# A change to a kernel

A Trainium2 kernel in raw Bass for eight cores. Each change is traced through the code before it is run; then its result is given, and at the end why.

## The inputs

From the reference program:

~~~python
D_MODEL = 1024
BATCH = 4
SEQ = 8192
DEPTH = 1
CHUNK = 64
MIX_WIDTH = D_MODEL
CONV_WIDTH = D_MODEL // 2
CONV_HEADS = 8
CONV_K = 31
GMLP_WIDTH = D_MODEL // 2
GMLP_HEADS = 8
GMLP_HEAD_DIM = GMLP_WIDTH // GMLP_HEADS
GMLP_CHUNK = 2 * CHUNK
IN_WIDTH = 2 * CONV_WIDTH + 2 * GMLP_WIDTH
D_FF = 2816
FFN_CONV_K = 3
NORM_EPS = 1e-6
LN_EPS = 1e-5
kernel_name = "hybrid_conformer_gmlp_convffn_block"
def setup_inputs(seed: int = 0) -> dict:
    key = jax.random.key(seed)
    ks = jax.random.split(key, 24)
    f32 = jnp.float32
    nrm = lambda k, s, scale: jax.random.normal(k, s, f32) * scale
    L = DEPTH
    return {
        "x": jax.random.normal(ks[0], (BATCH, SEQ, D_MODEL), f32),
        "mix_norm_g": 1.0 + nrm(ks[1], (L, D_MODEL), 0.02),
        "w_in": nrm(ks[2], (L, D_MODEL, IN_WIDTH), D_MODEL ** -0.5),
        "b_in": nrm(ks[3], (L, IN_WIDTH), 0.02),
        "conv_a_w": nrm(ks[4], (L, CONV_K, CONV_WIDTH), CONV_K ** -0.5),
        "conv_a_b": nrm(ks[5], (L, CONV_WIDTH), 0.02),
        "ln_a_g": 1.0 + nrm(ks[6], (L, CONV_WIDTH), 0.02),
        "ln_a_b": nrm(ks[7], (L, CONV_WIDTH), 0.02),
        "ln_b_g": 1.0 + nrm(ks[8], (L, GMLP_WIDTH), 0.02),
        "ln_b_b": nrm(ks[9], (L, GMLP_WIDTH), 0.02),
        "w_spatial": nrm(ks[10], (L, GMLP_HEADS, GMLP_CHUNK, GMLP_CHUNK), GMLP_CHUNK ** -0.5),
        "b_spatial": 1.0 + nrm(ks[11], (L, GMLP_HEADS, GMLP_CHUNK), 0.02),
        "w_out": nrm(ks[12], (L, MIX_WIDTH, D_MODEL), MIX_WIDTH ** -0.5),
        "ffn_norm_g": 1.0 + nrm(ks[13], (L, D_MODEL), 0.02),
        "w_up": nrm(ks[14], (L, D_MODEL, 2 * D_FF), D_MODEL ** -0.5),
        "conv_f_w": nrm(ks[15], (L, FFN_CONV_K, 2 * D_FF), FFN_CONV_K ** -0.5),
        "conv_f_b": nrm(ks[16], (L, 2 * D_FF), 0.02),
        "w_down": nrm(ks[17], (L, D_FF, D_MODEL), D_FF ** -0.5),
        "final_norm_g": 1.0 + nrm(ks[18], (D_MODEL,), 0.02),
    }
~~~

## The kernel

This version passes the check below. Parts that the changes do not touch are left out, as marked.

~~~python
import numpy as np
from contextlib import ExitStack
import concourse.bass as bass
import concourse.mybir as mybir
from concourse.bass_utils import run_bass_kernel_spmd
F32 = mybir.dt.float32
BF16 = mybir.dt.bfloat16
AF = mybir.ActivationFunctionType
ALU = mybir.AluOpType
NCORES = 8
D = 1024
SEQ = 8192
TOK = 4096
HALO = 128
TT = 512
NT = TOK // TT
DFF = 2816
NFC = DFF // 128
KD = D // 128
RMS_EPS = 1e-6
LN_EPS = 1e-5
NSLOT = 4
# ... lines 23 to 26 left out
C_BIN = 24
C_CB = 36
C_LAG = 40
C_LAB = 44
C_CFW = 48
# ... lines 32 to 42 stand in the diff
def tile_len(ti):
# ... lines 44 to 81 stand in the diff
        return stage[2]
    if stage[0] == "invv":
        return 3
    if stage[0] == "up":
        return 6 + stage[2]
# ... lines 87 to 89 left out
def bank_plan(order):
# ... lines 91 to 94 left out
    def take(label, hold=False):
        for _ in range(8):
            b = state["next"]
            state["next"] = (b + 1) % 8
            if b not in held:
                if hold:
                    held.add(b)
                count[b] += 1
                plan[label] = (b, count[b])
                return
        raise RuntimeError("all banks are held")
    for stage in order:
        kind = stage[0]
        if kind == "bsp":
# ... lines 109 to 115 stand in the diff
                take(stage + (e,))
        elif kind == "invv":
            for s in range(tile_len(stage[1]) // 128):
                take(stage + (s,))
        elif kind == "sp":
            for ch in range(4):
                take(stage + (ch,))
        elif kind == "conv":
            take(stage)
        elif kind == "st2":
# ... lines 126 to 139 left out
        elif kind == "dn":
            _, ti, sw, gi = stage
# ... lines 142 to 158 left out
def build_nc():
    nc = bass.Bass("TRN2", target_bir_lowering=False)
    dt = nc.dram_tensor
    xT = dt("xT", [D, HALO + TOK], F32, kind="ExternalInput").ap()
    w_in = dt("w_in", [D, 2048], F32, kind="ExternalInput").ap()
    w_out = dt("w_out", [D, D], F32, kind="ExternalInput").ap()
    w_up = dt("w_up", [D, 2 * DFF], F32, kind="ExternalInput").ap()
    w_down = dt("w_down", [DFF, D], F32, kind="ExternalInput").ap()
    vecs_d = dt("vecs", [128, NV], F32, kind="ExternalInput").ap()
    tiles_d = dt("tiles", [128, 2, 512], F32, kind="ExternalInput").ap()
# ... lines 169 to 174 stand in the diff
    xT_v = xT.rearrange("(k p) t -> p k t", p=128)
    outT_v = outT.rearrange("(k p) t -> p k t", p=128)
    w_in_v = w_in.rearrange("(k p) e -> p k e", p=128)
    w_out_v = w_out.rearrange("(k p) e -> p k e", p=128)
    w_up_v = w_up.rearrange("(k p) e -> p k e", p=128)
    w_dn_v = w_down.rearrange("(c p) e -> p c e", p=128)
    order = stage_order()
    plan = bank_plan(order)
    norm_no = {s[1:]: m for m, s in enumerate(x for x in order if x[0] == "sq")}
    uses = [s for s in order if unit_of(s) is not None]
    use_no = {s: n for n, s in enumerate(uses)}
# ... lines 186 to 190 left out
    for n, s in enumerate(uses):
        u, slot = unit_of(s), n % NSLOT
        if first_use[u] == n:
            cast_total[slot] += 64 if 6 <= u < 17 else 16
            keep_total[slot] += 16
            filled.append(cast_total[slot])
        else:
            load_total[slot] += 16
            filled.append(load_total[slot])
        kept.append(keep_total[slot])
# ... lines 201 to 207 stand in the diff
        o_done = [sem(f"o_done{k}") for k in range(KD)]
        full = [sem(f"ps_full{b}") for b in range(8)]
        free = [sem(f"ps_free{b}") for b in range(8)]
        p_zero = sem("p_zero")
        d_const = sem("d_const")
        d_wsm = sem("d_wsm")
        d_lbb = sem("d_lbb")
        d_diag = sem("d_diag")
        s_shift = sem("s_shift")
        a_sq = sem("a_sq")
        a_rstd = sem("a_rstd")
        d_y = sem("d_y")
        d_yh = sem("d_yh")
        a_gv = sem("a_gv")
        d_bn = sem("d_bn")
        a_rsb = sem("a_rsb")
        d_vln = sem("d_vln")
        d_sgu = sem("d_sgu")
        d_cev = sem("d_cev")
        d_var = sem("d_var")
        a_ra = sem("a_ra")
        d_lna = sem("d_lna")
        a_silu = sem("a_silu")
        a_up = sem("a_up")
        d_hist = sem("d_hist")
        d_v0 = sem("d_v0")
        p_add = sem("p_add")
# ... lines 235 to 244 stand in the diff
        a = sb("a", [128, 4, 31 + TT], BF16)
        ash = sb("ash", [128, 16, TT + 28], BF16)
        cu = sb("cu", [128, 4, TT], F32)
        vt = sb("vt", [128, 4, 512], F32)
        vln = sb("vln", [128, 4, 512], BF16)
        lbb = [vln[:, i, :] for i in range(2)]
        lbv = vt[:, 2, :]
# ... lines 252 to 260 stand in the diff
        bbuf = [sb(f"bb{i}", [128, TT], F32) for i in range(2)]
        ed = [sb(f"ed{i}", [128, NFC, 2, 2], F32) for i in range(2)]
# ... lines 263 to 272 stand in the diff
        bst = sb("bst", [128, 4, 6], F32)
        bag = sb("bag", [128, 4, 2], F32)
        rsb = sb("rsb", [128, 4], F32)
        psb = [es.enter_context(nc.psum_tensor(f"ps{i}", [128, 512], F32)) for i in range(8)]
        block = es.enter_context(nc.Block())
        vcol = lambda c: vecs[:, c:c + 1]
        bank = lambda label: psb[plan[label][0]]
        full_of = lambda label: (full[plan[label][0]], plan[label][1])
        free_of = lambda label: (free[plan[label][0]], plan[label][1])
        fsem = lambda label: full[plan[label][0]]
        rsem = lambda label: free[plan[label][0]]
        slot_w = lambda n: ring[n % NSLOT][:].rearrange("p (k e) -> p k e", k=KD)
# ... lines 285 to 292 stand in the diff
            if u < 4:
                return [(rv, w_in_v[:, :, IN_COLS[u]:IN_COLS[u] + 512])]
            if u < 6:
                return [(rv, w_out_v[:, :, (u - 4) * 512:(u - 3) * 512])]
            if u < 17:
                pairs = []
                for pr in range(2):
                    c0 = (2 * (u - 6) + pr) * 128
                    pairs.append((rv[:, :, 2 * pr * 128:(2 * pr + 1) * 128], w_up_v[:, :, c0:c0 + 128]))
                    pairs.append((rv[:, :, (2 * pr + 1) * 128:(2 * pr + 2) * 128], w_up_v[:, :, DFF + c0:DFF + c0 + 128]))
                return pairs
            sw, gi = divmod(u - 17, 3)
            f0, n = DN_GROUPS[gi]
# ... lines 306 to 313 left out
        dn_read = sem("dn_read")
        @block.tensor
        def _(pe):
# ... lines 317 to 323 left out
            for stage in order:
# ... lines 325 to 328 left out
                if kind == "bsp":
                    pe.wait_ge(d_lbb, 2)
                    pe.wait_ge(d_wsm, 8)
# ... lines 332 to 339 left out
                elif kind == "stat":
                    _, which, ti = stage
# ... lines 342 to 345 left out
                    pe.wait_ge(a_sq, m * KD + KD)
                    group(stage, [(onesm[:], mx[:, k, 0:T]) for k in range(KD)], bank(stage)[:, 0:T])
                elif kind == "in":
                    _, ti, u = stage
                    T = tile_len(ti)
                    w = slot_w(n)
                    if u == 0:
                        pe.wait_ge(d_y, norm_no["g1", ti] * KD + KD)
# ... lines 354 to 361 left out
                elif kind == "sp":
# ... lines 363 to 365 left out
                    for ch in range(4):
# ... lines 367 to 369 left out
                        for s in range(nsub):
                            for hh in range(2):
                                c0 = ch * 128 + hh * 64
# ... lines 373 to 375 left out
                elif kind == "conv":
                    _, ti, ch = stage
                    T = tile_len(ti)
                    if ti == 0:
                        pe.wait_ge(d_diag, 1)
# ... lines 381 to 389 left out
                elif kind == "st2":
                    ti = stage[1]
                    T = tile_len(ti)
                    for ch in range(4):
                        pe.wait_ge(*free_of(("conv", ti, ch)))
                    group(("mean", ti), [(ones5[:], y1[:, ch, 0:T]) for ch in range(4)], bank(("mean", ti))[:, 0:T])
                    group(("msq", ti), [(ones5[:], y1[:, 4 + ch, 0:T]) for ch in range(4)], bank(("msq", ti))[:, 0:T])
                elif kind == "out":
                    _, ti, u = stage
# ... lines 399 to 405 left out
                elif kind == "up":
                    _, ti, j = stage
                    w = slot_w(n)
                    if j == 0:
                        pe.wait_ge(d_y, norm_no["g2", ti] * KD + KD)
                        if ti == 1:
                            pe.wait_ge(d_yh, 1)
                    for pr in range(2):
# ... lines 414 to 418 left out
                        if ti == 1:
                            b, use = plan[("yh", jj)]
                            if use > 1:
                                pe.wait_ge(free[b], use - 1)
                            for v, wf in ((0, wg), (1, wv)):
                                for k in range(KD):
                                    mm = pe.matmul(psb[b][:, 2 * v:2 * v + 2], wf(k), yh[:, k, :], start=k == 0, stop=k == KD - 1)
                            mm.then_inc(full[b], 1)
                elif kind == "dn":
                    _, ti, sw, gi = stage
                    f0, cnt = DN_GROUPS[gi]
# ... lines 430 to 437 stand in the diff
                            pe.wait_ge(free[b], use - 1)
                        for c in range(cnt):
                            mm = pe.matmul(psb[b][:, :], rv[:, c, i * 128:(i + 1) * 128], g[:, f0 + c, :],
                                           start=f0 + c == 0, stop=f0 + c == NFC - 1)
                        if gi == 2 and i < 3:
                            mm.then_inc(full[b], 1)
                    if gi < 2:
# ... lines 445 to 448 left out
        def _(act):
            def gate_tail(ti, jj):
                ag = acc[set_of(ti, jj)][0]
                act.wait_ge(p_add, up_no(ti, jj) + 1)
                act.activation(out=ag[:, 2:TT], in_=ag[:, 2:TT], func=AF.Silu).then_inc(a_gate, 1)
            for stage in order:
                kind = stage[0]
                if kind == "sq":
                    _, which, ti = stage
                    T = tile_len(ti)
                    m = norm_no[which, ti]
                    if m > 0:
# ... lines 461 to 468 stand in the diff
                        if which == "g2":
# ... lines 470 to 483 stand in the diff
                    act.activation(out=st_r[:, 0:T], in_=bank(label)[:, 0:T], func=AF.Ln, bias=vcol(C_EPSR),
                                   scale=1.0).then_inc(rsem(label), 1)
                    act.wait_ge(*free_of(label))
                    act.activation(out=st_r[:, 0:T], in_=st_r[:, 0:T], func=AF.Exp, scale=-0.5).then_inc(a_rstd, 1)
                elif kind == "in" and stage[2] in (0, 2):
                    _, ti, u = stage
                    T = tile_len(ti)
                    for e in range(4):
# ... lines 492 to 499 stand in the diff
                            act.wait_ge(*free_of(("in", ti, 1, e)))
                            act.activation(out=cu[:, e, 0:T], in_=bank(label)[:, 0:T], func=AF.Gelu,
                                           bias=vcol(C_BIN + 8 + e), scale=1.0).then_inc(rsem(label), 1)
                elif kind == "invv":
                    ti = stage[1]
                    for s in range(tile_len(ti) // 128):
                        act.wait_ge(*free_of(stage + (s,)))
                        act.activation(out=vt[:, s, :], in_=vt[:, s, :], func=AF.Gelu).then_inc(a_gv, 1)
                elif kind == "vln":
# ... lines 509 to 517 left out
                elif kind == "conv":
                    _, ti, ch = stage
                    T = tile_len(ti)
                    act.wait_ge(*full_of(stage))
                    act.wait_ge(d_sgu, ti * 4 + ch + 1)
                    src = bank(stage)[:, 0:T]
# ... lines 524 to 527 left out
                elif kind == "lna":
                    ti = stage[1]
                    T = tile_len(ti)
                    act.wait_ge(*free_of(("msq", ti)))
                    if ti > 0:
                        act.wait_ge(d_lna, 8 * ti)
                    act.activation(out=st_ra[:, 0:T], in_=st_t[:, 0:T], func=AF.Ln, bias=vcol(C_EPSL), scale=1.0).then_inc(a_ra, 1)
                    act.wait_ge(a_ra, 2 * ti + 1)
                    act.activation(out=st_ra[:, 0:T], in_=st_ra[:, 0:T], func=AF.Exp, scale=-0.5).then_inc(a_ra, 1)
                    for ch in range(4):
                        act.wait_ge(d_lna, 8 * ti + 2 * ch + 2)
                        act.activation(out=mx[:, ch, 0:T], in_=cu[:, ch, 0:T], func=AF.Silu, bias=vcol(C_LAB + ch),
                                       scale=vcol(C_LAG + ch)).then_inc(a_silu, 1)
                elif kind == "up":
                    _, ti, j = stage
                    for jj in (2 * j, 2 * j + 1):
                        no = up_no(ti, jj)
                        ag, av = acc[set_of(ti, jj)]
                        gate, val = ("gate", ti, jj), ("val", ti, jj)
                        if ti == 1:
                            act.wait_ge(*full_of(("yh", jj)))
                            act.activation(out=hist[:, jj, :, 0:2], in_=bank(("yh", jj))[:, 0:4].rearrange("p (a b) -> p a b", a=2),
                                           func=AF.Identity, bias=0.0, scale=vcol(C_HM)).then_inc(rsem(("yh", jj)), 1)
                        act.wait_ge(*full_of(gate))
                        if no >= 2:
                            act.wait_ge(p_add, no - 1)
                        if no >= NSET:
                            act.wait_ge(p_g, no - NSET + 1)
                        act.activation(out=ag[:, 2:TT], in_=bank(gate)[:, 2:TT], func=AF.Identity,
                                       bias=vcol(C_CFB + jj), scale=vcol(C_CFW + 88 + jj))
                        act.activation(out=bbuf[jj % 2][:, 2:TT], in_=bank(gate)[:, 1:TT - 1], func=AF.Identity, bias=0.0,
                                       scale=vcol(C_CFW + 44 + jj)).then_inc(a_up, 1)
                        act.wait_ge(*full_of(val))
                        act.activation(out=av[:, 2:TT], in_=bank(val)[:, 2:TT], func=AF.Identity,
                                       bias=vcol(C_CFB + NFC + jj), scale=vcol(C_CFW + 88 + NFC + jj)).then_inc(a_up, 1)
                        if jj > 0:
                            gate_tail(ti, jj - 1)
# ... lines 565 to 580 stand in the diff
                    dve.tensor_copy(out=lbb[0], in_=lbv).then_inc(d_lbb, 1)
                    dve.wait_ge(d_lbb, 1)
                    dve.tensor_tensor(out=lbb[1], in0=lbv, in1=lbb[0], op=ALU.subtract).then_inc(d_lbb, 1)
                    dve.wait_ge(*full_of(stage))
# ... lines 585 to 610 stand in the diff
                elif kind == "in" and stage[2] == 1:
                    ti = stage[1]
                    T = tile_len(ti)
                    if ti == 0:
                        dve.wait_ge(p_zero, 1)
                    if ti > 0:
                        dve.wait_ge(d_cev, ti)
                    for e in range(4):
                        label = stage + (e,)
                        dve.wait_ge(*free_of(("in", ti, 0, e)))
                        dve.wait_ge(*full_of(label))
                        dve.scalar_tensor_tensor(out=a[:, e, 30:30 + T], in0=bank(label)[:, 0:T], scalar=vcol(C_BIN + e),
                                                 in1=cu[:, e, 0:T], op0=ALU.add, op1=ALU.mult).then_inc(rsem(label), 1)
                elif kind == "invv":
                    ti = stage[1]
                    for s in range(tile_len(ti) // 128):
# ... lines 627 to 634 stand in the diff
                        dve.wait_ge(d_bn, 2 * no + 1)
                        dve.bn_aggr(out=bag[:, s, :], in_=bst[:, s, :]).then_inc(d_bn, 1)
                elif kind == "vln":
                    ti = stage[1]
                    dve.wait_ge(a_rsb, 2 * ti + 2)
                    for s in range(tile_len(ti) // 128):
                        dve.tensor_scalar(out=vln[:, s, :], in0=vt[:, s, :], scalar1=bag[:, s, 0:1], scalar2=rsb[:, s:s + 1],
                                          op0=ALU.subtract, op1=ALU.mult).then_inc(d_vln, 1)
                elif kind == "sp":
# ... lines 644 to 646 left out
                    for ch in range(4):
                        label = stage + (ch,)
                        dve.wait_ge(*full_of(label))
                        if ch == 0:
                            dve.wait_ge(*free_of(("bsp",)))
                        else:
                            dve.wait_ge(d_sgu, ti * 4 + ch)
                        dve.scalar_tensor_tensor(out=st_t[:, 0:T].rearrange("p (s t) -> p s t", t=128),
# ... lines 655 to 657 left out
                                                 op0=ALU.mult, op1=ALU.add).then_inc(rsem(label), 1)
                        dve.wait_ge(*free_of(label))
                        dve.wait_ge(*free_of(("in", ti, 2, ch)))
                        dve.tensor_tensor(out=mx[:, 4 + ch, 0:T], in0=st_t[:, 0:T], in1=cu[:, ch, 0:T], op=ALU.mult).then_inc(d_sgu, 1)
                elif kind == "cev":
# ... lines 663 to 665 left out
                    dve.tensor_scalar(out=a[:, :, 0:30], in0=a[:, :, T:T + 30], scalar1=vcol(C_HM if ti == 0 else C_ONE),
                                      scalar2=None, op0=ALU.mult).then_inc(d_cev, 1)
                elif kind == "lna":
# ... lines 669 to 671 left out
                    dve.wait_ge(*full_of(mean))
                    dve.tensor_copy(out=st_mu[:, 0:T], in_=bank(mean)[:, 0:T]).then_inc(rsem(mean), 1)
                    dve.wait_ge(*free_of(mean))
                    dve.tensor_tensor(out=st_t[:, 0:T], in0=st_mu[:, 0:T], in1=st_mu[:, 0:T], op=ALU.mult).then_inc(d_var, 1)
                    dve.wait_ge(d_var, ti + 1)
                    dve.wait_ge(*full_of(msq))
                    dve.tensor_tensor(out=st_t[:, 0:T], in0=bank(msq)[:, 0:T], in1=st_t[:, 0:T], op=ALU.subtract).then_inc(rsem(msq), 1)
                    for ch in range(4):
                        dve.wait_ge(*free_of(("conv", ti, ch)))
                        dve.tensor_tensor(out=cu[:, ch, 0:T], in0=cu[:, ch, 0:T], in1=st_mu[:, 0:T], op=ALU.subtract).then_inc(d_lna, 1)
                        dve.wait_ge(d_lna, 8 * ti + 2 * ch + 1)
                        dve.wait_ge(a_ra, 2 * ti + 2)
                        dve.tensor_tensor(out=cu[:, ch, 0:T], in0=cu[:, ch, 0:T], in1=st_ra[:, 0:T], op=ALU.mult).then_inc(d_lna, 1)
                elif kind == "out":
                    _, ti, u = stage
# ... lines 687 to 693 stand in the diff
                    _, ti, j = stage
                    for jj in (2 * j, 2 * j + 1):
                        no = up_no(ti, jj)
                        h0 = 4 * (ti - 1)
                        ag, av = acc[set_of(ti, jj)]
                        gate, val = ("gate", ti, jj), ("val", ti, jj)
                        gp, vp = bank(gate), bank(val)
                        ends = lambda p: p[:, 0:TT].rearrange("p (a b) -> p a b", b=2)[:, 0:TT // 2:TT // 2 - 1, :]
                        kept_cols = lambda v: hist[:, jj, v, h0 + 2:h0 + 6].rearrange("p (a b) -> p a b", b=2)
                        dve.wait_ge(a_up, 2 * no + 1)
                        dve.tensor_copy(out=kept_cols(0), in_=ends(gp)).then_inc(d_hist, 1)
                        dve.scalar_tensor_tensor(out=ag[:, 2:TT], in0=gp[:, 0:TT - 2], scalar=vcol(C_CFW + jj), in1=ag[:, 2:TT],
                                                 op0=ALU.mult, op1=ALU.add).then_inc(rsem(gate), 1)
                        dve.wait_ge(a_up, 2 * no + 2)
                        dve.tensor_copy(out=kept_cols(1), in_=ends(vp)).then_inc(d_hist, 1)
                        dve.scalar_tensor_tensor(out=av[:, 2:TT], in0=vp[:, 0:TT - 2], scalar=vcol(C_CFW + NFC + jj), in1=av[:, 2:TT],
                                                 op0=ALU.mult, op1=ALU.add).then_inc(d_v0, 1)
                        dve.wait_ge(d_v0, no + 1)
# ... lines 712 to 744 stand in the diff
        @block.gpsimd
        def _(pool):
            def gate_mul(ti, jj):
                ag, av = acc[set_of(ti, jj)]
                pool.wait_ge(a_gate, up_no(ti, jj) + 1)
                pool.wait_ge(*free_of(("val", ti, jj)))
                if jj == 0 and ti > 1:
                    pool.wait_ge(*full_of(("dn", ti - 1, 7)))
                pool.tensor_tensor(out=g[:, jj, 2:TT], in0=ag[:, 2:TT], in1=av[:, 2:TT], op=ALU.mult).then_inc(p_g, 1)
            pool.memset(a[:], 0.0).then_inc(p_zero, 1)
            loaded = 0
            for stage in order:
                kind = stage[0]
                n = use_no.get(stage)
                while n is not None and loaded < min(n + NSLOT, len(uses)):
                    u = unit_of(uses[loaded])
                    if first_use[u] == loaded:
# ... lines 762 to 764 left out
                        for dst, src in load_pairs(u, loaded % NSLOT):
                            pool.dma_start(out=dst, in_=src).then_inc(w_cast[loaded % NSLOT], 16)
                    loaded += 1
                if kind == "up":
                    _, ti, j = stage
                    for jj in (2 * j, 2 * j + 1):
                        ag = acc[set_of(ti, jj)][0]
                        pool.wait_ge(*free_of(("gate", ti, jj)))
                        pool.tensor_tensor(out=ag[:, 2:TT], in0=ag[:, 2:TT], in1=bbuf[jj % 2][:, 2:TT], op=ALU.add).then_inc(p_add, 1)
                        if jj > 0:
                            gate_mul(ti, jj - 1)
                        if jj == NFC - 1:
                            gate_mul(ti, jj)
# ... lines 778 to 784 stand in the diff
                kind = stage[0]
                n = use_no.get(stage)
                while n is not None and loaded < min(n + NSLOT, len(uses)):
                    u = unit_of(uses[loaded])
                    slot = loaded % NSLOT
                    if first_use[u] == loaded:
                        sp.wait_ge(w_cast[slot], filled[loaded])
                        sp.dma_start(out=scr[u], in_=ring[slot][:]).then_inc(w_kept[slot], 16)
                    else:
                        sp.wait_ge(*unit_read(loaded - NSLOT))
                        if kept[loaded - NSLOT]:
                            sp.wait_ge(w_kept[slot], kept[loaded - NSLOT])
                        sp.wait_ge(w_kept[first_use[u] % NSLOT], kept[first_use[u]])
                        sp.dma_start(out=ring[slot][:], in_=scr[u]).then_inc(w_full[slot], 16)
                    loaded += 1
                if kind == "shift":
                    ti = stage[1]
                    T = tile_len(ti)
                    if ti == 0:
                        sp.wait_ge(p_zero, 1)
                    else:
                        sp.wait_ge(d_cev, ti)
                        sp.wait_ge(*full_of(("conv", ti - 1, 3)))
                    for e in range(4):
                        sp.wait_ge(*free_of(("in", ti, 1, e)))
                    by_chunk = ash[:].rearrange("p (c j) w -> p c j w", j=4)
                    for r in range(4):
                        for j in range(4):
# ... lines 813 to 833 stand in the diff
def _host_inputs(x, mix_norm_g, w_in, b_in, conv_a_w, conv_a_b, ln_a_g, ln_a_b, ln_b_g, ln_b_b,
                 w_spatial, b_spatial, w_out, ffn_norm_g, w_up, conv_f_w, conv_f_b, w_down, final_norm_g):
    f = lambda v: np.asarray(v, dtype=np.float32)
    x = f(x)
    col = lambda v, n: f(v).reshape(n, 128).T
    vecs = np.zeros((128, NV), np.float32)
    vecs[:, C_G1:C_G1 + 8] = col(mix_norm_g[0], 8)
    vecs[:, C_G2:C_G2 + 8] = col(ffn_norm_g[0], 8)
    vecs[:, C_G3:C_G3 + 8] = col(final_norm_g, 8)
    vecs[:, C_BIN:C_BIN + 12] = col(f(b_in[0])[:1536], 12)
    vecs[:, C_CB:C_CB + 4] = col(conv_a_b[0], 4)
    vecs[:, C_LAG:C_LAG + 4] = col(ln_a_g[0], 4)
    vecs[:, C_LAB:C_LAB + 4] = col(ln_a_b[0], 4)
    cfw = f(conv_f_w[0])
    for tap in range(3):
        vecs[:, C_CFW + tap * 44:C_CFW + (tap + 1) * 44] = col(cfw[tap], 44)
    vecs[:, C_CFB:C_CFB + 44] = col(conv_f_b[0], 44)
    vecs[:, C_LBG:C_LBG + 4] = col(ln_b_g[0], 4)
    vecs[:, C_ONE] = 1.0
    vecs[:, C_EPSR] = RMS_EPS
    vecs[:, C_EPSL] = LN_EPS
# ... lines 855 to 861 stand in the diff
    wsT = np.ascontiguousarray(f(w_spatial[0]).transpose(2, 0, 1))
    maskT = np.triu(np.ones((128, 128), np.float32))
    bsr = np.repeat(f(b_spatial[0]), 64, axis=0).reshape(4, 128, 128).transpose(1, 0, 2)
    common = {
# ... lines 866 to 872 stand in the diff
        b, half = divmod(c, 2)
        t0 = half * TOK
        xt = np.zeros((D, HALO + TOK), np.float32)
        xt[:, HALO:] = x[b, t0:t0 + TOK, :].T
        v = vecs.copy()
        if half:
# ... lines 879 to 885 left out
def kernel(**inputs):
# ... lines 887 to 890 left out
    for c in range(NCORES):
        b, half = divmod(c, 2)
        out[b, half * TOK:(half + 1) * TOK, :] = res.results[c]["outT"].T
    return out
~~~

## The check

Each version is built for the chip and then run in the instruction-level simulator with its race detector on. The run must end, and the outputs must be finite and agree with the reference within bounds. A version can fail by a data race, a semaphore race, a deadlock, NaN or inf, wrong values, a read of memory that it has not written, or a refusal by the build. The simulator fills memory that was never written with NaN and refuses most reads of bytes that still belong to an earlier tile.

## Change 1, to the kernel above

~~~diff
--- before.py
+++ after.py
@@ -32,11 +32,12 @@
 C_CFB = 180
 C_HM = 224
 C_ONE = 225
-C_CAW = 226
-C_LBG = C_CAW + 128
+C_LBG = 226
 C_EPSR = C_LBG + 4
 C_EPSL = C_EPSR + 1
 NV = C_EPSL + 1
+NX = 3
+EDGES = ((0, 8), (8, 16), (16, 22))
 IN_COLS = {0: 512, 1: 0, 2: 1024, 3: 1536}
 DN_GROUPS = ((0, 8), (8, 8), (16, 6))
 G_COL = {"g1": C_G1, "g2": C_G2, "g3": C_G3}
@@ -44,38 +45,73 @@
     return HALO if ti == 0 else TT
 def tile_col(ti):
     return 0 if ti == 0 else HALO + (ti - 1) * TT
-def mixer_order(ti):
-    head = [("sq", "g1", ti), ("stat", "g1", ti), ("y", "g1", ti)]
-    mid = [("in", ti, 0), ("in", ti, 1), ("in", ti, 2), ("shift", ti), ("invv", ti), ("vln", ti), ("cev", ti), ("sp", ti),
-           ("conv", ti, 0), ("conv", ti, 1), ("conv", ti, 2), ("conv", ti, 3), ("st2", ti), ("lna", ti), ("out", ti, 4), ("out", ti, 5)]
-    tail = [("sq", "g2", ti), ("stat", "g2", ti), ("y", "g2", ti)]
-    return head + mid + tail
-MIX_SLOTS = (4, 5, 5, 6, 6, 7, 7, 7, 7, 9, 9, 9, 9, 10, 10, 11, 11, 13, 13, 14, 14, 15)
+def norm_order(which, ti):
+    return [("sq", which, ti), ("stat", which, ti), ("y", which, ti, 0), ("y", which, ti, 1)]
+def front_order(ti):
+    return norm_order("g1", ti) + [("in", ti, 0), ("in", ti, 1), ("in", ti, 2), ("shift", ti), ("invv", ti), ("vln", ti), ("cev", ti)]
+def back_order(ti):
+    return [("sp", ti)] + [("conv", ti, ch) for ch in range(4)] + [("st2", ti), ("lna", ti), ("out", ti, 4), ("out", ti, 5)]
+def load_x(ti):
+    return [("lx", ti, part) for part in range(4)]
 def stage_order():
-    order = [("lx", 0, 0, 8), ("lx", 1, 0, 8)]
-    halo = mixer_order(0)
-    order += halo[:4] + [("bsp",), ("diag",)] + halo[4:]
-    order += [("yh",), ("lx", 2, 0, 8)]
-    order += mixer_order(1)
+    order = load_x(0) + load_x(1)
+    halo = front_order(0)
+    order += halo[:5] + [("bsp",), ("diag",)] + halo[5:] + back_order(0) + norm_order("g2", 0) + [("yh",)]
+    order += load_x(2) + load_x(3)
+    order += front_order(1) + back_order(1) + norm_order("g2", 1)
     for ti in range(1, NT + 1):
         between = {}
-        if ti > 1:
-            between.setdefault(0, []).append(("sq", "g3", ti - 1))
-            between.setdefault(1, []).extend([("stat", "g3", ti - 1), ("y", "g3", ti - 1)])
-            if ti + 1 <= NT:
-                between[1] += [("lx", ti + 1, 0, 4), ("lx", ti + 1, 4, 8)]
-            for i, slot in enumerate((3, 4, 5, 6)):
-                between.setdefault(slot, []).append(("store", ti - 1, (i, 4 + i)))
-        if ti + 1 <= NT:
-            for stage, slot in zip(mixer_order(ti + 1), MIX_SLOTS):
-                between.setdefault(slot, []).append(stage)
+        def put(slot, *stages):
+            between.setdefault(slot, []).extend(stages)
+        nxt, far = ti + 1, ti + 2
+        if ti == 1:
+            n1 = norm_order("g1", 2)
+            put(0, *n1, ("in", 2, 0))
+            put(1, ("in", 2, 1))
+            put(2, ("in", 2, 2), ("shift", 2))
+            put(3, ("invv", 2), ("vln", 2), ("cev", 2))
+        else:
+            n3 = norm_order("g3", ti - 1)
+            put(0, n3[0])
+            put(1, n3[1], n3[2])
+            put(2, n3[3])
+            for i in range(4):
+                put(3 + i, ("store", ti - 1, (2 * i, 2 * i + 1)))
+            if far <= NT:
+                for i, stage in enumerate(load_x(far)):
+                    put(7 + i, stage)
+            if nxt <= NT:
+                put(1, ("vln", nxt))
+                put(2, ("cev", nxt))
+        if nxt <= NT:
+            put(5, ("sp", nxt))
+            put(6, ("conv", nxt, 0), ("conv", nxt, 1))
+            put(7, ("conv", nxt, 2), ("conv", nxt, 3))
+            put(8, ("st2", nxt), ("lna", nxt))
+            put(10, ("out", nxt, 4))
+            put(11, ("out", nxt, 5))
+            n2 = norm_order("g2", nxt)
+            if far <= NT:
+                n1 = norm_order("g1", far)
+                put(12, n1[0])
+                put(12, n1[1], n1[2], n1[3], n2[0])
+                put(13, n2[1], ("in", far, 0))
+                put(14, n2[2], n2[3], ("in", far, 1))
+                put(15, ("in", far, 2), ("shift", far))
+                put(16, ("invv", far))
+            else:
+                put(12, n2[0])
+                put(13, n2[1])
+                put(14, n2[2], n2[3])
         units = [("up", ti, j) for j in range(11)] + [("dn", ti, sw, gi) for sw in range(2) for gi in range(3)]
         for slot, stage in enumerate(units):
+            if slot in (5, 9, 11):
+                order.append(("edgemul", ti, {5: 0, 9: 1, 11: 2}[slot]))
             order.append(stage)
-            if stage[0] == "up" and stage[2] == 10:
-                order.append(("edge", ti))
+            if slot in (3, 7, 10):
+                order.append(("edge", ti, {3: 0, 7: 1, 10: 2}[slot]))
             order += between.get(slot, [])
-    order += [("sq", "g3", NT), ("stat", "g3", NT), ("y", "g3", NT), ("store", NT, tuple(range(KD)))]
+    order += norm_order("g3", NT) + [("store", NT, tuple(range(KD)))]
     return order
 def unit_of(stage):
     if stage[0] in ("in", "out"):
@@ -109,7 +145,7 @@
             take(stage)
         elif kind == "stat":
             take(stage, hold=True)
-        elif kind == "y":
+        elif kind == "y" and stage[3] == 0:
             held.discard(plan[("stat", stage[1], stage[2])][0])
         elif kind == "in":
             for e in range(4):
@@ -169,6 +205,7 @@
     wsT_d = dt("wsT", [128, 8, 128], F32, kind="ExternalInput").ap()
     mask_d = dt("maskT", [128, 128], F32, kind="ExternalInput").ap()
     bs_d = dt("bs", [128, 4, 128], F32, kind="ExternalInput").ap()
+    taps_d = dt("taps", [128, 128], F32, kind="ExternalInput").ap()
     ident_d = dt("ident", [128, 32], F32, kind="ExternalInput").ap()
     outT = dt("outT", [D, TOK], F32, kind="ExternalOutput").ap()
     scr = dt("scr", [NUNIT, 128, SLOT_EL], BF16, kind="Internal").ap()
@@ -201,7 +238,7 @@
     with ExitStack() as es:
         sem = lambda name: es.enter_context(nc.semaphore(name))
         cst = sem("cst")
-        x_in = [[sem(f"x_in{i}_{k}") for k in range(2)] for i in range(2)]
+        x_in = [sem(f"x_in{i}") for i in range(NX)]
         w_cast = [sem(f"w_cast{i}") for i in range(NSLOT)]
         w_full = [sem(f"w_full{i}") for i in range(NSLOT)]
         w_kept = [sem(f"w_kept{i}") for i in range(NSLOT)]
@@ -235,10 +272,11 @@
         a_gate = sem("a_gate")
         p_g = sem("p_g")
         d_edge = sem("d_edge")
+        d_edgemul = sem("d_edgemul")
         a_edge = sem("a_edge")
         sb = lambda name, shape, dtp: es.enter_context(nc.sbuf_tensor(name, shape, dtp))
         ring = [sb(f"ring{i}", [128, SLOT_EL], BF16) for i in range(NSLOT)]
-        xbuf = [sb(f"xb{i}", [128, KD, TT], F32) for i in range(2)]
+        xbuf = [sb(f"xb{i}", [128, KD, TT], F32) for i in range(NX)]
         y = sb("y", [128, KD, TT], BF16)
         y1 = sb("y1", [128, KD, TT], BF16)
         mx = sb("mx", [128, KD, TT], BF16)
@@ -252,9 +290,7 @@
         bs = vt[:, 3, :].rearrange("p (c t) -> p c t", c=4)
         wsT = vt[:, 0:2, :].rearrange("p a (b c) -> p (a b) c", c=128)
         st_r = sb("st_r", [128, TT], F32)
-        st_mu = sb("st_mu", [128, TT], F32)
-        st_t = sb("st_t", [128, TT], F32)
-        st_ra = sb("st_ra", [128, TT], F32)
+        st_mu, st_t, st_ra = vt[:, 1, :], vt[:, 2, :], vt[:, 3, :]
         g = sb("g", [128, NFC, TT], BF16)
         acc = [[sb(f"acc{i}{j}", [128, TT], F32) for j in range(2)] for i in range(NSET)]
         hist = sb("hist", [128, NFC, 2, 2 + 4 * NT], F32)
@@ -263,10 +299,11 @@
         bsp = sb("bsp", [128, 4, 128], F32)
         yh = sb("yh", [128, KD, 2], BF16)
         diag = sb("diag", [128, 128, 32], BF16)
-        maskT = sb("mask_s", [128, 128], F32)
+        maskT = acc[0][0][:, 0:128]
+        ident = acc[0][1][:, 0:32]
+        taps = acc[1][0][:, 0:128]
         wsm = sb("wsm", [128, 8, 128], BF16)
         tiles = sb("tiles_s", [128, 512], F32)
-        ident = sb("ident_s", [128, 32], F32)
         vecs = sb("vecs_s", [128, NV], F32)
         onesm = sb("onesm", [128, 128], BF16)
         ones5 = sb("ones5", [128, 128], BF16)
@@ -285,8 +322,6 @@
         up_no = lambda ti, jj: (ti - 1) * NFC + jj
         set_of = lambda ti, jj: up_no(ti, jj) % NSET
         vt_no = lambda ti: 0 if ti == 0 else 1 + (ti - 1) * 4
-        def final_tile(ti, k):
-            return cu[:, k, 0:TT] if k < 4 else vt[:, k - 4, 0:TT]
         def load_pairs(u, slot):
             r = ring[slot]
             rv = r[:].rearrange("p (k e) -> p k e", k=KD)
@@ -430,8 +465,7 @@
                     rv = ring[n % NSLOT][:, 0:cnt * 512].rearrange("p (c e) -> p c e", c=cnt)
                     if sw == 0:
                         pe.wait_ge(p_g, up_no(ti, f0 + cnt - 1) + 1)
-                    if sw == 0 and gi == 0:
-                        pe.wait_ge(d_edge, 7 * ti)
+                        pe.wait_ge(d_edgemul, 3 * (ti - 1) + gi + 1)
                     for i in range(4):
                         b, use = plan[("dn", ti, sw * 4 + i)]
                         if gi == 0 and use > 1:
@@ -461,8 +495,9 @@
                         before = [x for x in norm_no if norm_no[x] == m - 1][0]
                         act.wait_ge(*full_of(("stat",) + before))
                     if which == "g1":
-                        act.wait_ge(x_in[ti % 2][0], 16 * (ti // 2 + 1))
-                        act.wait_ge(x_in[ti % 2][1], 16 * (ti // 2 + 1))
+                        act.wait_ge(x_in[ti % NX], 64 * (ti // NX + 1))
+                        if ti > 0:
+                            act.wait_ge(*full_of(("out", ti - 1, 7)))
                     if which == "g2":
                         act.wait_ge(*full_of(("out", ti, 7)))
                     for k in range(KD):
@@ -470,14 +505,14 @@
                             act.wait_ge(*free_of(("out", ti, k)))
                         if which == "g3":
                             act.wait_ge(*free_of(("dn", ti, k)))
-                        act.activation(out=mx[:, k, 0:T], in_=xbuf[ti % 2][:, k, 0:T], func=AF.Square).then_inc(a_sq, 1)
-                elif kind == "y":
-                    _, which, ti = stage
+                        act.activation(out=mx[:, k, 0:T], in_=xbuf[ti % NX][:, k, 0:T], func=AF.Square).then_inc(a_sq, 1)
+                elif kind == "y" and stage[3] == 0:
+                    _, which, ti, _ = stage
                     T = tile_len(ti)
                     m = norm_no[which, ti]
                     label = ("stat", which, ti)
                     if m == 0:
-                        act.wait_ge(cst, 16 * 7)
+                        act.wait_ge(cst, 16 * 8)
                     else:
                         act.wait_ge(d_y, m * KD)
                     act.wait_ge(*full_of(label))
@@ -492,8 +527,6 @@
                         label = stage + (e,)
                         act.wait_ge(*full_of(label))
                         if u == 0:
-                            if ti >= 3:
-                                act.wait_ge(o_done[e], 16 * (ti - 2))
                             act.activation(out=cu[:, e, 0:T], in_=bank(label)[:, 0:T], func=AF.Sigmoid,
                                            bias=vcol(C_BIN + 4 + e), scale=1.0).then_inc(rsem(label), 1)
                         else:
@@ -565,16 +598,17 @@
                         if jj == NFC - 1:
                             gate_tail(ti, jj)
                 elif kind == "edge":
-                    ti = stage[1]
-                    act.wait_ge(d_edge, 7 * (ti - 1) + 6)
-                    act.activation(out=ed[1][:, :, 0, :], in_=ed[0][:, :, 0, :], func=AF.Silu).then_inc(a_edge, 1)
+                    _, ti, grp = stage
+                    f0, f1 = EDGES[grp]
+                    act.wait_ge(d_edge, 18 * (ti - 1) + 6 * grp + 6)
+                    act.activation(out=ed[1][:, f0:f1, 0, :], in_=ed[0][:, f0:f1, 0, :], func=AF.Silu).then_inc(a_edge, 1)
         @block.vector
         def _(dve):
             dve.memset(onesm[:], 1.0 / D).then_inc(d_const, 1)
             dve.memset(ones5[:], 1.0 / 512).then_inc(d_const, 1)
-            dve.wait_ge(cst, 16 * 7)
+            dve.wait_ge(cst, 16 * 8)
             for h in range(8):
-                dve.tensor_tensor(out=wsm[:, h, :], in0=wsT[:, h, :], in1=maskT[:], op=ALU.mult).then_inc(d_wsm, 1)
+                dve.tensor_tensor(out=wsm[:, h, :], in0=wsT[:, h, :], in1=maskT, op=ALU.mult).then_inc(d_wsm, 1)
             for stage in order:
                 kind = stage[0]
                 if kind == "bsp":
@@ -585,26 +619,25 @@
                     dve.tensor_tensor(out=bsp[:], in0=bank(stage)[:, :].rearrange("p (c t) -> p c t", c=4), in1=bs,
                                       op=ALU.add).then_inc(rsem(stage), 1)
                 elif kind == "diag":
-                    dve.tensor_tensor(out=diag[:], in0=vecs[:, C_CAW:C_CAW + 128].unsqueeze(2).to_broadcast([128, 128, 32]),
-                                      in1=ident[:].unsqueeze(1).to_broadcast([128, 128, 32]), op=ALU.mult).then_inc(d_diag, 1)
+                    dve.tensor_tensor(out=diag[:], in0=taps.unsqueeze(2).to_broadcast([128, 128, 32]),
+                                      in1=ident.unsqueeze(1).to_broadcast([128, 128, 32]), op=ALU.mult).then_inc(d_diag, 1)
                 elif kind == "y":
-                    _, which, ti = stage
+                    _, which, ti, half = stage
                     T = tile_len(ti)
                     m = norm_no[which, ti]
                     dve.wait_ge(a_rstd, m + 1)
-                    for k in range(KD):
+                    for k in range(4 * half, 4 * half + 4):
+                        src = xbuf[ti % NX][:, k, 0:T]
                         if which == "g3":
-                            dst = final_tile(ti, k)
+                            dst = src
                             dve.wait_ge(*free_of(("dn", ti, k)))
-                            if ti > 1:
-                                dve.wait_ge(o_done[k], 16 * (ti - 1))
                         elif which == "g1":
                             dst = y1[:, k, 0:T]
                         else:
                             dst = y[:, k, 0:T]
                             dve.wait_ge(*free_of(("out", ti, k)))
-                        dve.scalar_tensor_tensor(out=dst, in0=xbuf[ti % 2][:, k, 0:T], scalar=vcol(G_COL[which] + k),
-                                                 in1=st_r[:, 0:T], op0=ALU.mult, op1=ALU.mult).then_inc(d_y, 1)
+                        dve.scalar_tensor_tensor(out=dst, in0=src, scalar=vcol(G_COL[which] + k), in1=st_r[:, 0:T],
+                                                 op0=ALU.mult, op1=ALU.mult).then_inc(d_y, 1)
                 elif kind == "yh":
                     dve.wait_ge(d_y, norm_no["g2", 0] * KD + KD)
                     dve.tensor_copy(out=yh[:], in_=y[:, :, HALO - 2:HALO]).then_inc(d_yh, 1)
@@ -627,8 +660,6 @@
                         label = stage + (s,)
                         no = vt_no(ti) + s
                         dve.wait_ge(*full_of(label))
-                        if ti >= 3:
-                            dve.wait_ge(o_done[4 + s], 16 * (ti - 2))
                         dve.tensor_tensor(out=vt[:, s, :], in0=bank(label)[:, :], in1=tiles[:], op=ALU.add).then_inc(rsem(label), 1)
                         dve.wait_ge(a_gv, no + 1)
                         dve.bn_stats(out=bst[:, s, :], in_=vt[:, s, :]).then_inc(d_bn, 1)
@@ -687,7 +718,7 @@
                     T = tile_len(ti)
                     for dc in range((u - 4) * 4, (u - 4) * 4 + 4):
                         label = ("out", ti, dc)
-                        dst = xbuf[ti % 2][:, dc, 0:T]
+                        dst = xbuf[ti % NX][:, dc, 0:T]
                         dve.wait_ge(*full_of(label))
                         dve.tensor_tensor(out=dst, in0=dst, in1=bank(label)[:, 0:T], op=ALU.add).then_inc(rsem(label), 1)
                 elif kind == "up":
@@ -712,33 +743,39 @@
                         dve.scalar_tensor_tensor(out=av[:, 2:TT], in0=vp[:, 1:TT - 1], scalar=vcol(C_CFW + 44 + NFC + jj),
                                                  in1=av[:, 2:TT], op0=ALU.mult, op1=ALU.add).then_inc(rsem(val), 1)
                 elif kind == "edge":
-                    ti = stage[1]
+                    _, ti, grp = stage
+                    f0, f1 = EDGES[grp]
                     h0 = 4 * (ti - 1)
-                    e0 = 7 * (ti - 1)
-                    taps = lambda tap: (vecs[:, C_CFW + tap * 44:C_CFW + tap * 44 + 44].rearrange("p (v j) -> p j v", v=2)
-                                        .unsqueeze(3).to_broadcast([128, NFC, 2, 2]))
-                    bias = vecs[:, C_CFB:C_CFB + 44].rearrange("p (v j) -> p j v", v=2).unsqueeze(3).to_broadcast([128, NFC, 2, 2])
-                    raw = lambda tap: hist[:, :, :, h0 + tap:h0 + tap + 2]
-                    dve.wait_ge(d_hist, 2 * NFC * ti)
+                    e0 = 18 * (ti - 1) + 6 * grp
+                    spread = lambda c: (vecs[:, c:c + 44].rearrange("p (v j) -> p j v", v=2)[:, f0:f1, :]
+                                        .unsqueeze(3).to_broadcast([128, f1 - f0, 2, 2]))
+                    raw = lambda tap: hist[:, f0:f1, :, h0 + tap:h0 + tap + 2]
+                    e_sum, e_term = ed[0][:, f0:f1, :, :], ed[1][:, f0:f1, :, :]
+                    dve.wait_ge(d_hist, 2 * NFC * (ti - 1) + 2 * f1)
                     if ti == 1:
-                        dve.wait_ge(*free_of(("yh", NFC - 1)))
-                    dve.tensor_tensor(out=ed[0][:], in0=raw(0), in1=taps(0), op=ALU.mult).then_inc(d_edge, 1)
+                        dve.wait_ge(*free_of(("yh", f1 - 1)))
+                    dve.tensor_tensor(out=e_sum, in0=raw(0), in1=spread(C_CFW), op=ALU.mult).then_inc(d_edge, 1)
                     for tap in (1, 2):
                         if tap == 2:
                             dve.wait_ge(d_edge, e0 + 3)
-                        dve.tensor_tensor(out=ed[1][:], in0=raw(tap), in1=taps(tap), op=ALU.mult).then_inc(d_edge, 1)
+                        dve.tensor_tensor(out=e_term, in0=raw(tap), in1=spread(C_CFW + 44 * tap), op=ALU.mult).then_inc(d_edge, 1)
                         dve.wait_ge(d_edge, e0 + 2 * tap)
-                        dve.tensor_tensor(out=ed[0][:], in0=ed[0][:], in1=ed[1][:], op=ALU.add).then_inc(d_edge, 1)
+                        dve.tensor_tensor(out=e_sum, in0=e_sum, in1=e_term, op=ALU.add).then_inc(d_edge, 1)
                     dve.wait_ge(d_edge, e0 + 5)
-                    dve.tensor_tensor(out=ed[0][:], in0=ed[0][:], in1=bias, op=ALU.add).then_inc(d_edge, 1)
-                    dve.wait_ge(d_edge, e0 + 6)
-                    dve.wait_ge(a_edge, ti)
-                    dve.tensor_tensor(out=g[:, :, 0:2], in0=ed[1][:, :, 0, :], in1=ed[0][:, :, 1, :], op=ALU.mult).then_inc(d_edge, 1)
+                    dve.tensor_tensor(out=e_sum, in0=e_sum, in1=spread(C_CFB), op=ALU.add).then_inc(d_edge, 1)
+                elif kind == "edgemul":
+                    _, ti, grp = stage
+                    f0, f1 = EDGES[grp]
+                    no = 3 * (ti - 1) + grp + 1
+                    dve.wait_ge(d_edge, 6 * no)
+                    dve.wait_ge(a_edge, no)
+                    dve.tensor_tensor(out=g[:, f0:f1, 0:2], in0=ed[1][:, f0:f1, 0, :], in1=ed[0][:, f0:f1, 1, :],
+                                      op=ALU.mult).then_inc(d_edgemul, 1)
                 elif kind == "dn" and stage[3] == 2:
                     _, ti, sw, _ = stage
                     for dc in range(sw * 4, sw * 4 + 4):
                         label = ("dn", ti, dc)
-                        dst = xbuf[ti % 2][:, dc, 0:TT]
+                        dst = xbuf[ti % NX][:, dc, 0:TT]
                         dve.wait_ge(*full_of(label))
                         dve.wait_ge(*free_of(("out", ti, dc)))
                         dve.tensor_tensor(out=dst, in0=dst, in1=bank(label)[:, :], op=ALU.add).then_inc(rsem(label), 1)
@@ -778,7 +815,7 @@
         @block.sync
         def _(sp):
             for dst, src in ((vecs[:], vecs_d), (tiles[:], tiles_d[:, 0, :]), (lbv, tiles_d[:, 1, :]), (wsT, wsT_d),
-                             (maskT[:], mask_d), (bs, bs_d), (ident[:], ident_d)):
+                             (maskT, mask_d), (bs, bs_d), (ident, ident_d), (taps, taps_d)):
                 sp.dma_start(out=dst, in_=src).then_inc(cst, 16)
             loaded = 0
             for stage in order:
@@ -813,21 +850,21 @@
                             sp.dma_start(out=by_chunk[32 * r:32 * r + 32, :, j, 0:T + 28],
                                          in_=a[32 * j:32 * j + 32, :, r:r + T + 28]).then_inc(s_shift, 16)
                 elif kind == "lx":
-                    _, ti, k0, k1 = stage
+                    _, ti, part = stage
                     T, c0 = tile_len(ti), tile_col(ti)
-                    if ti == 2:
+                    k = 2 * part
+                    if ti == NX:
                         sp.wait_ge(d_y, norm_no["g2", 0] * KD + KD)
-                    if ti > 2:
-                        sp.wait_ge(d_y, norm_no["g3", ti - 2] * KD + KD)
-                    for half in range(k0 // 4, k1 // 4):
-                        sp.dma_start(out=xbuf[ti % 2][:, 4 * half:4 * half + 4, 0:T],
-                                     in_=xT_v[:, 4 * half:4 * half + 4, c0:c0 + T]).then_inc(x_in[ti % 2][half], 16)
+                    if ti > NX:
+                        sp.wait_ge(o_done[k], 16 * (ti - NX))
+                        sp.wait_ge(o_done[k + 1], 16 * (ti - NX))
+                    sp.dma_start(out=xbuf[ti % NX][:, k:k + 2, 0:T], in_=xT_v[:, k:k + 2, c0:c0 + T]).then_inc(x_in[ti % NX], 16)
                 elif kind == "store":
                     _, ti, ks = stage
                     oc = (ti - 1) * TT
                     for k in ks:
                         sp.wait_ge(d_y, norm_no["g3", ti] * KD + k + 1)
-                        sp.dma_start(out=outT_v[:, k, oc:oc + TT], in_=final_tile(ti, k)).then_inc(o_done[k], 16)
+                        sp.dma_start(out=outT_v[:, k, oc:oc + TT], in_=xbuf[ti % NX][:, k, :]).then_inc(o_done[k], 16)
             for k in range(KD):
                 sp.wait_ge(o_done[k], 16 * NT)
     return nc
@@ -855,7 +892,7 @@
     caw = f(conv_a_w[0])
     taps = np.zeros((32, 512), np.float32)
     taps[:31] = caw
-    vecs[:, C_CAW:C_CAW + 128] = taps.reshape(8, 4, 16, 32).transpose(1, 3, 2, 0).reshape(128, 128)
+    taps = np.ascontiguousarray(taps.reshape(8, 4, 16, 32).transpose(1, 3, 2, 0).reshape(128, 128))
     tiles = np.empty((128, 2, 512), np.float32)
     tiles[:, 0, :] = f(b_in[0])[None, 1536:2048]
     tiles[:, 1, :] = f(ln_b_b[0])[None, :]
@@ -866,7 +903,7 @@
         "w_in": np.ascontiguousarray(f(w_in[0])), "w_out": np.ascontiguousarray(f(w_out[0])),
         "w_up": np.ascontiguousarray(f(w_up[0])), "w_down": np.ascontiguousarray(f(w_down[0])),
         "tiles": tiles, "wsT": wsT, "maskT": maskT, "bs": np.ascontiguousarray(bsr),
-        "ident": np.tile(np.eye(32, dtype=np.float32), (4, 1)),
+        "taps": taps, "ident": np.tile(np.eye(32, dtype=np.float32), (4, 1)),
     }
     in_maps = []
     for c in range(NCORES):
~~~

### Trace

**Step 1. The hunks.**
- Constants: C_CAW leaves `vecs`, C_LBG becomes 226, NV 232; NX = 3 and EDGES arrive.
- Orders: norms get two `y` halves, `lx` has four parts, `edge` has three groups, `edgemul` is new, and the mixer runs further ahead.
- `bank_plan`: the stat bank is released at `y` half 0.
- `taps_d` input; `x_in` is one semaphore per buffer; `d_edgemul` is new.
- SBUF: third `xbuf`; `st_mu, st_t, st_ra` are `vt[:, 1..3, :]`; mask, ident and taps sit in `acc`.
- PE: `dn` waits `d_edgemul`.
- ACT: `sq` g1 waits `x_in` and `("out", ti - 1, 7)`; `o_done` waits go; `edge` runs per group.
- DVE: g3 `y` is in place; edges are split; `o_done` waits go.
- SP: eight constant DMAs, new `lx`, stores from `xbuf`.
- Host: `taps` is passed separately.

**Step 2. Does SBUF still fit?** Bytes per partition, taking a 4096-element ring slot: ring 32768, xbuf 49152, y/y1/mx 24576, a 4344, ash 17280, cu+vt+vln 20480, st_r 2048, g 22528, hist 5984, bbuf 4096, ed 704, bsp 2048, yh 32, diag 8192, wsm 2048, tiles 2048, vecs 928, ones 512, bst/bag/rsb 144. That is 199912. `acc` adds 4096 per set, and NSET is in left-out lines. Three sets give 212200, against the about 208 KiB that the Trainium skill's SBUF page leaves as usable. Two sets give 208104; four would not fit. Rounding to 32 bytes adds 24. `acc[1][0]` requires at least two sets. The printed lines do not settle NSET, so a small risk stays.

**Step 3. The constants in `acc`.** SP writes `maskT`, `ident` and `taps`; DVE and ACT wait `cst` at 16 * 8, which matches eight DMAs. DVE reads the mask for wsm and the others in `diag`. Can ACT write acc[0][0] at tile 1, jj 0 (no `p_g` wait) too early? It waits `full_of(gate)`, and PE waits `d_y` of ("g2", 1), which DVE increments after `diag`. Ordered.

**Step 4. The statistics inside `vt`.** For the halo, `lbv`, `bs` and `wsT` are read by DVE before `sp` writes `vt[:, 2, 0:128]`; `sp` also waits `free_of(("bsp",))`. For a middle tile, nxt = 4: `invv` runs at slot 16 of the preceding pass, `vln` at slot 1, `sp` at slot 5, `lna` at slot 8, and the next `invv` at slot 16. The `vln` reads precede `st_t` writes on DVE, a strict FIFO engine, and `sp` waits for PE's result.

ACT writes `vt[:, 3]` in `lna` only after `free_of(("msq", ti))`, which DVE increments behind its `vln` reads. The next `invv` could overwrite `st_t` while ACT reads it, but DVE has passed `dve.wait_ge(a_ra, 2 * ti + 2)` by then. `st_mu` and `st_ra` are last read by DVE itself; ACT waits `d_lna`, PE's `out` waits `a_silu` and DVE waits `full_of` the `out` results before the next `invv`, so the aliasing holds.

**Step 5. The three x buffers.** Tiles 0, 3, 6 use buffer 0. Four DMAs give 64, and ACT waits 64, 128, 192. Loading tile 3 waits `d_y` of ("g2", 0), the last user of tile 0's buffer; that also follows ACT's wait for 64. Tile 4 waits `o_done[k]`, `o_done[k + 1]` at 16: stores of tile 1 are at slots 3 to 6 of pass 2 and the loads at 7 to 10. Tile 2's stores are issued later on SP, so no later increment can fill that count. Tile 8 loads in pass 6 after stores of tile 5, at 80. The final wait is 128, eight stores per chunk.

In-place g3 `y` overwrites bytes ACT squared; `a_rstd` comes after that norm's squares and stat. Each store waits for `k + 1` of its norm. The `o_done` waits removed from ACT and DVE protected `cu` and `vt` from stores that no longer read them.

**Step 6. Norm numbering and `st_r`.** The sequence at pass 2 is g3 of 1, g1 of 4, g2 of 3. Each norm's two halves add eight to `d_y` before the next norm's halves; ACT waits `d_y >= m * KD` before rewriting `st_r`. ACT handles only half 0, so `a_rstd` rises once per norm. `s[1:]` of `sq` is still (which, ti).

**Step 7. `mx`, `y1`, `y`, `cu`.** `sq` g1 of tile 3 at slot 12 overwrites `mx`, which `out` of tile 2 read at slots 10 and 11; `act.wait_ge(*full_of(("out", ti - 1, 7)))` orders it. `sq` g2 follows the g1 stat by the existing `before` wait. DVE's `sp` write of `mx[4 + ch]` follows g3 `y`, whose `a_rstd` follows PE's stat read.

`y1` is rewritten at slot 12 after DVE waited for both st2 results at slot 8. ACT's conv writes to it wait for `conv` on PE, behind `invv`; PE's matmuls complete in order. `y` at slot 14 follows every `up` result of that pass. `cu` at slot 13 is written by ACT after it waits `full_of` the `in` results, which PE computes behind its `a_silu` wait in `out`, so ACT's own Silu reads are covered, and the DVE writes were waited through `d_lna`.

**Step 8. The edges.** One group increments `d_edge` 1 + 4 + 1 = 6 times: the waits e0+2, +3, +4, +5 fit, and ACT's threshold is 18(ti-1)+6grp+6. Group 0 follows slot 3, so jj 0..7 are counted: 2 * 8 in `d_hist`. Groups 1 and 2 follow jj 15 and 21. `edgemul` waits 6 * no and `a_edge` no; the last is no = 24, matching 144 in `d_edge`.

Could `edgemul` at slot 5 overwrite `g[:, 0:8, 0:2]` while the previous `dn` reads it? DVE passed `full_of` ("dn", ti-1, 7) in its `dn` stage. Pool writes columns 2 onward only. PE waits 3(ti-1)+gi+1 before each first-sweep group, and all three `edgemul`s precede or meet slot 11. The next edge's `e_term` write follows DVE's own read of `ed[1]`, which is covered: PE's `dn` waits `d_edgemul`, and DVE waits `full_of` that `dn`.

**Step 9. Can the new order lock up?** All engines walk one list. Stat of g2 is held from slot 13 to 14 over four `in` results and the `dn` banks: at most five held, so three remain. ACT frees those `in` results before needing anything later. `shift` of far waits `conv` 3 of nxt (slot 7) and `cev` (slot 2), both earlier. Weight prefetch waits for earlier readers and for earlier weight DMAs. The `bank_plan` lines for `dn` are left out, but nothing printed makes a cycle.

**Step 10. Operands.** `taps` and `ident` are plain F32 SBUF views starting at partition 0; `e_sum`, `spread` and `raw` all have shape [128, f1-f0, 2, 2]. The host `taps` is [128, 128].

**Step 11. Weighing.** No printed access is left unordered. The riskiest new access is `vt` shared with the statistics, closed by `dve.wait_ge(a_ra, 2 * ti + 2)` and the `msq` release. The residual doubt is the SBUF total with the unseen NSET. The forecast is a pass.

Verdict before the run: it passes the check (chance of passing: 87 in 100).

### Result

The version passed the check. It also gave the right result on a Trainium2 chip.

## Why change 1 passed

A near version failed with a data race:

~~~text
RaceCondition: Single-core race (core 0)
WRITE(mx) without proper synchronization with prior op READ(mx) which is PE instruction #1753, but this WRITE is only synchronized with PE instructions through #1728.
Prior Instruction I-2039 :  PE Matmult out=[dt.float32@ps6_set:[[512, 128], [1, 512]]] in=[dt.bfloat16@mx_set:[[4096, 128], [1, 512]], dt.bfloat16@ring3_set+384:[[4096, 128], [1, 128]]] start_tensor_calc=True stop_tensor_calc=False tile_size=(128, 128) tile_position=(0, 0) 
Current Instruction I-9731 : ACT Activation out=[dt.bfloat16@mx_set:[[4096, 128], [1, 512]]] in=[dt.float32@xb0_set:[[4096, 128], [1, 512]], 0, 1, 0] func=ActivationFunctionType.Square  update:S[a_sq]++1
~~~

From that version to this one:

~~~diff
--- before.py
+++ after.py
@@ -497,4 +497,6 @@
                     if which == "g1":
                         act.wait_ge(x_in[ti % NX], 64 * (ti // NX + 1))
+                        if ti > 0:
+                            act.wait_ge(*full_of(("out", ti - 1, 7)))
                     if which == "g2":
                         act.wait_ge(*full_of(("out", ti, 7)))
~~~

The place most likely to break is `mx`. ACT's g1 `sq` overwrites all of it, and PE's `out` matmuls for the previous tile read it. In the new order these can meet: in pass 1, ("out", 2, 4) and ("out", 2, 5) follow slots 10 and 11, and the squares of tile 3 follow slot 12. The general `before` wait covers only the preceding norm's stat, which here is ("stat", "g1", 2), long before those matmuls. The kernel before the change placed g1 after g2 of the previous tile, so that same wait sufficed there.

`act.wait_ge(*full_of(("out", ti - 1, 7)))` closes it. It waits for the last output label, and the Trainium skill says matmuls complete in program order, so every earlier read of `mx` is done.

The near version lacks exactly that wait. Its message names an ACT Square from `xb0` into `mx` against PE #1753, synchronised only through #1728. The `ring3` read at offset 384 fits the fourth output group of a slot. Counted along the order from 0, ("out", 2, 4) is weight use 27, in slot 27 % 4 = 3, and ("out", 2, 5) is use 29, in slot 1. So the group is ("out", 2, 3) and the squares are those of tile 3. The rule, that one engine's rewrite must be synchronized with another engine's prior read of the same bytes, comes from the code and the message. The race is the detector's report; only the passing version is shown to have run on the chip.

The trace in hindsight. Step 7 decided it: it quotes the wait that the near version lacks. Step 11 named the shared `vt` as riskiest; the near run shows `mx` breaking once its wait is gone.

Two details are false for pass 1. Step 7 lets the `sp` write of `mx` follow g3 `y`, but pass 1 has no g3 norm; there `y` of g1 for tile 2 orders that write in the same way. Step 9 says "`cev` (slot 2)"; pass 1 puts `("cev", 2)` at slot 3. Its conclusion stands, since that still precedes `("shift", 3)` at slot 15.

Recounted: 199912 bytes without `acc`, 212200 with three sets; 144 in `d_edge`; `x_in` 64, 128, 192. Step 2 rested on unseen NSET and an assumed rounding; the pass shows the total fits. Step 9's five held banks rest on left-out `dn` lines; the run ended without deadlock.

To carry over. When a stage that rewrites a shared buffer is moved ahead of another stage, check that its wait still reaches the last reader; here the wait on the preceding norm's stat no longer covered the `out` matmuls that read `mx`.
